# A change to a kernel

A Trainium2 kernel in Tile. Each change is traced through the code before it is run; then its result is given, and at the end why.

## The inputs

From the reference program:

~~~python
D_MODEL = 2048
BATCH = 1
SEQ = 512
DEPTH = 1
PLE_DIM = 256
HEAD_DIM = 128
ATTN_HEADS = 8
RET_HEADS = 8
ATTN_WIDTH = ATTN_HEADS * HEAD_DIM
RET_WIDTH = RET_HEADS * HEAD_DIM
MIX_WIDTH = ATTN_WIDTH + RET_WIDTH
IN_COLS = 3 * ATTN_WIDTH + 4 * RET_WIDTH
D_FF = -(-(8 * D_MODEL) // (3 * 256)) * 256
MOBA_BLOCK = 256
MOBA_TOPK = 3
MOBA_Q_CHUNK = 32
RET_CHUNK = 128
ROPE_THETA = 10000.0
RMS_EPS = 1e-6
NEG_INF = -1e30
kernel_name = "hymba_moba_retnet_hybrid_layer"
_drawn_inputs = setup_inputs
def setup_inputs(seed: int = 0) -> dict:
    key = jax.random.key(seed)
    ks = jax.random.split(key, 20)
    f32 = jnp.float32
    nrm = lambda k, shape, fan: jax.random.normal(k, shape, f32) * (fan ** -0.5)
    gain = lambda k, shape: 1.0 + 0.05 * jax.random.normal(k, shape, f32)
    return {
        "x": jax.random.normal(ks[0], (BATCH, SEQ, D_MODEL), f32),
        "p": jax.random.normal(ks[1], (DEPTH, BATCH, SEQ, PLE_DIM), f32),
        "g_mix": gain(ks[2], (DEPTH, D_MODEL)),
        "w_in": nrm(ks[3], (DEPTH, D_MODEL, IN_COLS), D_MODEL),
        "q_norm": gain(ks[4], (DEPTH, HEAD_DIM)),
        "k_norm": gain(ks[5], (DEPTH, HEAD_DIM)),
        "g_ret": gain(ks[6], (DEPTH, RET_WIDTH)),
        "w_o": nrm(ks[7], (DEPTH, MIX_WIDTH, D_MODEL), MIX_WIDTH),
        "g_ffn": gain(ks[8], (DEPTH, D_MODEL)),
        "w_gate": nrm(ks[9], (DEPTH, D_MODEL, D_FF), D_MODEL),
        "w_up": nrm(ks[10], (DEPTH, D_MODEL, D_FF), D_MODEL),
        "w_down": nrm(ks[11], (DEPTH, D_FF, D_MODEL), D_FF),
        "g_ple": gain(ks[12], (DEPTH, D_MODEL)),
        "w_ple_gate": nrm(ks[13], (DEPTH, D_MODEL, D_MODEL), D_MODEL),
        "b_ple_gate": 0.01 * jax.random.normal(ks[14], (DEPTH, D_MODEL), f32),
        "w_ple_proj": nrm(ks[15], (DEPTH, PLE_DIM, D_MODEL), PLE_DIM),
    }
def setup_inputs(seed=0):
    import zlib
    import numpy as np
    out = dict(_drawn_inputs(seed))
    spreads = {}
    factors = {'q_norm': 8.0, 'k_norm': 8.0, 'g_ret': 2.746, 'g_ple': 23.881, 'b_ple_gate': 200.0}
    for name, (base, spread) in spreads.items():
        noise = np.random.default_rng([zlib.crc32(name.encode()), seed]).standard_normal(out[name].shape)
        drawn = base * np.exp(spread * noise) if base else spread * noise
        out[name] = __import__('jax').numpy.asarray(drawn.astype(out[name].dtype))
    for name, factor in factors.items():
        out[name] = (out[name] * factor).astype(out[name].dtype)
    return out
~~~

## The kernel

This version passes the check below. Parts that the changes do not touch are left out, as marked.

~~~python
import math
from contextlib import ExitStack
import numpy as np
import concourse.bass as bass
import concourse.tile as tile
from concourse import mybir
from concourse._compat import with_exitstack
F32 = mybir.dt.float32
F32R = mybir.dt.float32r
BF16 = mybir.dt.bfloat16
AF = mybir.ActivationFunctionType
ALU = mybir.AluOpType
AX = mybir.AxisListType
P = 128
T = 512
D = 2048
NB = T // P
NC = D // P
NS = D // 512
HD = 128
NPAIR = 4
DFF = 5632
FS = DFF // 512
EPS = 1e-6
NEG = -1e30
# ... lines 26 to 44 stand in the diff
            nc.vector.tensor_tensor(L, src, H.bitcast(F32), op=ALU.subtract)
        else:
            nc.scalar.activation(H, src, AF.Copy, scale=scale)
            nc.vector.scalar_tensor_tensor(L, src, scale, H.bitcast(F32),
                                           op0=ALU.mult, op1=ALU.subtract)
    def weights(src, kc=2, first=None):
        pool = raw_pools[0]
        raw_pools.append(raw_pools.pop(0))
        raw = pool.tile([P, kc, 1024 // kc], F32, name="raw", tag="raw", bufs=2)
        wh = wp.tile([P, kc, 1024 // kc], F32R, name="wh", tag="wh")
        wl = wp.tile([P, kc, 1024 // kc], F32R, name="wl", tag="wl")
        for part in [slice(c, c + 1) for c in range(kc)] if first else [slice(0, kc)]:
            if first:
                first(part.start)
# ... lines 59 to 68 stand in the diff
        n = 1024 // kc
        accs = [bank() for _ in range(NB)]
        nch = kc * len(units)
        for u, src in enumerate(units):
            wh, wl = weights(src, kc, act if then is not None and u == 0 else None)
            ks = [act(u * kc + c) for c in range(kc)]
            for b in range(NB):
                for c in range(kc):
                    k = u * kc + c
                    aH, aL = ks[c]
                    mm3(accs[b][:, :n], aH[:, b * P:(b + 1) * P], aL[:, b * P:(b + 1) * P],
                        wh[:, c, :], wl[:, c, :], k == 0, k == nch - 1)
        if then is not None:
            then()
        for b in range(NB):
            evac(b, accs[b])
    def cols(units, act, evac, kc=2, late=1):
        nf = 8 // kc
        accs = [bank() for _ in range(nf)]
        nch = kc * len(units)
        groups = [[u] for u in range(len(units) - late)] + [list(range(len(units) - late, len(units)))]
        for group in groups:
            ws = [weights(units[u], kc) for u in group]
            for f in range(nf):
                for u, (wh, wl) in zip(group, ws):
                    for c in range(kc):
                        k = u * kc + c
                        aH, aL = act[k]
                        mm3(accs[f], wh[:, c, f * P:(f + 1) * P], wl[:, c, f * P:(f + 1) * P],
                            aH, aL, k == 0, k == nch - 1)
        for f in range(nf):
            evac(f, accs[f])
    def add_into_x(units_of, act, after=None):
        for n in range(NS):
            def evac(f, acc, n=n):
                k = 4 * n + f
                nc.vector.tensor_tensor(xt[k], acc, xt[k], op=ALU.add)
                if after is not None:
                    after(k)
            cols(units_of(n), act, evac)
    def gained(k, g):
        H = actp.tile([P, T], F32R, name="actH", tag="actH")
        L = actp.tile([P, T], F32R, name="actL", tag="actL")
        split(H, L, xt[k], g[:, k:k + 1])
        return H, L
    def squares(total, k, tmp):
        if k == 0:
            nc.scalar.activation(total, xt[k], AF.Square)
        else:
            nc.scalar.activation(tmp, xt[k], AF.Square)
            nc.vector.tensor_tensor(total, total, tmp, op=ALU.add)
    def power(dst, src, n):
        nc.gpsimd.tensor_tensor(dst, src, neghalf[:, :1].to_broadcast([P, n]), op=ALU.pow)
    def rms_of(src, parts, tmp, n, r):
        split(*parts, src)
        st = tp_p.tile([P, NB, P], F32, name="tp", tag="tp")
        for k, part in enumerate(parts):
            nc.tensor.matmul(st.rearrange("p b t -> p (b t)"), ones, part, start=k == 0, stop=k == 1)
        d = tmp.rearrange("p (b t) -> p b t", b=NB)
        nc.vector.tensor_tensor(d, st, ident[:, None, :].to_broadcast([P, NB, P]), op=ALU.mult)
        nc.vector.tensor_reduce(r, d, axis=AX.X, op=ALU.add)
        nc.vector.tensor_scalar(r, r, 1.0 / n, EPS, op0=ALU.mult, op1=ALU.add)
        power(r, r, NB)
    def over_partitions(r):
        tp = tp_p.tile([P, T], F32, name="tp", tag="tp")
        for b in range(NB):
            nc.tensor.transpose(tp[:, b * P:(b + 1) * P], r[:, b:b + 1].to_broadcast([P, P]), ident)
        return tp
    def norm_of(total, parts, r, bc):
        rms_of(total, parts, total, D, r)
        nc.scalar.activation(bc, over_partitions(r), AF.Copy)
    ident = consts.tile([P, P], F32)
    ones = consts.tile([P, P], F32R)
    neghalf = consts.tile([P, 1], F32)
    gm = consts.tile([P, NC], F32)
# ... lines 144 to 158 stand in the diff
    for _ in range(10):
        nc.tensor.matmul(idle, zeros[:, :P], zeros, start=True, stop=True)
    def rp_tile(name, shape=(P, T)):
        return ap.tile(list(shape), F32, name=name, tag="rp", bufs=4)
    def rm_tile(name, shape=(P, T)):
        return ap.tile(list(shape), F32, name=name, tag="rm", bufs=4)
    def two_rm():
        return [ap.tile([P, T], F32R, name="sqs", tag="rm", bufs=4) for _ in range(2)]
    def h_chunk(k):
        if k == len(hT):
            nc.sync.dma_start(xt[k], xT[k * P:(k + 1) * P, :])
            hT.append(gained(k, gm))
        return hT[k]
# ... lines 172 to 178 stand in the diff
        nc.sync.dma_start(ident, ident_c)
# ... lines 180 to 186 stand in the diff
                                        ap=[[0, P], [HD, 2], [1, HD]]))
        total = rm_tile("total")
        for k in range(NC):
            squares(total, k, rm_tile("sq"))
        norm_of(total, two_rm(), rstd1, bc1)
        nc.vector.tensor_tensor(rstd1sq, rstd1, rstd1, op=ALU.mult)
    def load_ropeT():
        t = ap.tile([P, 2, T], F32, name="ropeT", tag="rope")
        nc.sync.dma_start(t, ropeT_c)
        nc.vector.tensor_tensor(t, t, bc1[:, None, :].to_broadcast([P, 2, T]), op=ALU.mult)
        tab[0] = t
    def qk_pair():
        H = ap.tile([P, T], F32R, name="qkH", tag="qkH", bufs=4)
        L = ap.tile([P, T], F32R, name="qkL", tag="qkL", bufs=4)
        return H, L
    def v_of(i):
        vH = [ap.tile([P, 256], F32R, name="vH", tag="vH", bufs=4) for _ in range(NB)]
        vL = [ap.tile([P, 256], F32R, name="vL", tag="vL", bufs=4) for _ in range(NB)]
        rows([wv[i, u] for u in range(NC // 4)], h_chunk,
             lambda b, acc: split(vH[b], vL[b], acc[:, :256], rstd1[:, b:b + 1]), kc=4)
        return vH, vL
    def p_tiles():
        PH = ap.tile([P, 1664], F32R, name="PH", tag="PH")
        PL = ap.tile([P, 1664], F32R, name="PL", tag="PL")
        return PH, PL
    def weighted(v, ps, j):
        vH, vL = v
        PH, PL = ps
        hd = slice(j * HD, (j + 1) * HD)
        o = at_p.tile([P, T], F32, name="at", tag="at")
        for kb in range(NB):
            q0 = min(kb, 2) * P
            at = slice(384 * kb + q0, 384 * kb + T)
            mm3(o[:, q0:], vH[kb][:, hd], vL[kb][:, hd], PH[:, at], PL[:, at], kb == 0, kb == NB - 1)
        return o
    def mix_tiles():
        return (mixp.tile([P, T], F32R, name="mixH"), mixp.tile([P, T], F32R, name="mixL"))
    def qk_attn(i, then=None):
        made = []
        def evac(b, acc):
            z = rp_tile("z", (P, 2, 2, HD))
            a4 = acc.rearrange("p (s h d) -> p s h d", s=2, h=2)
            nc.vector.tensor_tensor(z, a4, gain[:, :, None, :].to_broadcast([P, 2, 2, HD]), op=ALU.mult)
            ms = stat.tile([P, 4], F32, name="ms")
            m = rm_tile("m", (P, 4, 2, HD // 2))
            for j in range(4):
                nc.scalar.activation(m[:, j].rearrange("p u e -> p (u e)"), acc[:, j * HD:(j + 1) * HD],
                                     AF.Square, accum_out=ms[:, j:j + 1])
            nc.vector.tensor_scalar(ms, ms, rstd1sq[:, b:b + 1], 1.0 / HD, op0=ALU.mult, op1=ALU.mult)
            nc.vector.tensor_scalar(ms, ms, EPS, None, op0=ALU.add)
            rs = stat.tile([P, 4], F32, name="rs")
            power(rs, ms, 4)
            nc.vector.tensor_scalar(rs, rs, rstd1[:, b:b + 1], None, op0=ALU.mult)
            z3 = z.rearrange("p s h d -> p (s h) d")
            zh = z.rearrange("p s h (u e) -> p (s h) u e", u=2)
            sn = tab[0][:, 1, b, :].rearrange("p (u e) -> p u e", u=2)
            for u in range(2):
                nc.gpsimd.tensor_tensor(m[:, :, u, :], zh[:, :, 1 - u, :],
                                        sn[:, u:u + 1, :].to_broadcast([P, 4, HD // 2]), op=ALU.mult)
            nc.vector.tensor_tensor(z3, z3, tab[0][:, 0, b:b + 1, :].to_broadcast([P, 4, HD]), op=ALU.mult)
            nc.vector.tensor_tensor(z3, z3, m.rearrange("p f u e -> p f (u e)"), op=ALU.add)
            nc.vector.tensor_tensor(z3, z3, rs[:, :, None].to_broadcast([P, 4, HD]), op=ALU.mult)
            made.append(z)
        rows([wqk[i, u] for u in range(NC // 2)], h_chunk, evac, then=then)
        return made
    def attend(z, v, j):
        got = []
        for s in range(2):
            tp = tp_p.tile([P, T], F32, name="tp", tag="tp")
            for b in range(NB):
                nc.tensor.transpose(tp[:, b * P:(b + 1) * P], z[b][:, s, j, :], ident)
            H, L = qk_pair()
            split(H, L, tp)
            got += [H, L]
        qH, qL, kH, kL = got
        PH, PL = p_tiles()
        nc.vector.tensor_scalar(PH[:, 1408:1536], ident, 0.0, None, op0=ALU.mult)
        nc.vector.tensor_scalar(PL[:, 1408:1536], ident, 0.0, None, op0=ALU.mult)
        for qb in range(NB):
# ... lines 266 to 268 left out
            s = at_p.tile([P, T], F32, name="at", tag="at")
# ... lines 270 to 279 left out
            tp = tp_p.tile([P, T], F32, name="tp", tag="tp")
# ... lines 281 to 283 left out
            split(blocks(PH), blocks(PL), tp[:, :nk].rearrange("p (k c) -> p k c", c=P))
        o = weighted(v, (PH, PL), j)
        mH, mL = mix_tiles()
        split(mH, mL, o)
        return mH, mL
    def qk_ret(i):
        made = []
        def evac(f, acc):
            z = rm_tile("zr")
            nc.scalar.activation(z, acc, AF.Copy)
            m = rm_tile("mr")
            half = HD // 2
            nc.scalar.dma_start(m[:half], z[half:])
            nc.scalar.dma_start(m[half:], z[:half])
            cs, sn = tab[0][:, 0, :], tab[0][:, 1, :]
            nc.vector.tensor_tensor(z, z, cs, op=ALU.mult)
            nc.vector.tensor_tensor(m, m, sn, op=ALU.mult)
            nc.vector.tensor_tensor(z, z, m, op=ALU.add)
            H, L = qk_pair()
            split(H, L, z)
            made.append((H, L))
        cols([wqk[i, u] for u in range(NC // 2)], hT, evac)
        return made
    def gate_of(i):
        sg = []
        def evac(f, acc):
            t = rp_tile("sg")
            nc.vector.tensor_tensor(t, acc, bc1, op=ALU.mult)
            nc.scalar.activation(t, t, AF.Silu)
            sg.append(t)
        cols([wg[i, u] for u in range(NC // 4)], hT, evac, kc=4)
        return sg
    def retain(qk, v, j, h):
        (qH, qL), (kH, kL) = qk[j], qk[2 + j]
        dec = ap.tile([P, P + T], F32, name="dec", tag="dec")
        nc.sync.dma_start(dec, decay_c[h])
        PH, PL = p_tiles()
        for kb in range(NB):
            q0 = min(kb, 2) * P
            n = T - q0
            d0 = P - (kb * P - q0)
            s = at_p.tile([P, T], F32, name="at", tag="at")
            k = slice(kb * P, (kb + 1) * P)
            mm3(s[:, :n], kH[:, k], kL[:, k], qH[:, q0:], qL[:, q0:], True, True)
            pf = ap.tile([P, T], F32, name="pt", tag="pt", bufs=2)
            nc.vector.tensor_tensor(pf[:, :n], s[:, :n], dec[:, d0:d0 + n], op=ALU.mult)
            at = slice(384 * kb + q0, 384 * kb + T)
            split(PH[:, at], PL[:, at], pf[:, :n])
        o = weighted(v, (PH, PL), j)
        sq = ap.tile([P, T], F32, name="pt", tag="pt", bufs=2)
        nc.scalar.activation(sq, o, AF.Square)
        r = rp_tile("r")
        nc.scalar.activation(r, o, AF.Copy, scale=gr[:, h:h + 1])
        rs = stat.tile([P, NB], F32, name="rs")
        rms_of(sq, two_rm(), sq, HD, rs)
        nc.vector.tensor_tensor(r, over_partitions(rs), r, op=ALU.mult)
        return r
    def gated(r, sg):
        nc.vector.tensor_tensor(r, r, sg, op=ALU.mult)
        mH, mL = mix_tiles()
        split(mH, mL, r)
        return mH, mL
    def out_proj(i, mix, after=None):
        add_into_x(lambda n: [w_o[i, n]], mix, after)
    qk, v = qk_attn(0, load_rest), v_of(0)
    mix = None
    for i in range(2 * NPAIR):
        attn = i < NPAIR
        if attn:
            made = [attend(qk, v, j) for j in range(2)]
        else:
            made = [retain(qk, v, j, 2 * (i - NPAIR) + j) for j in range(2)]
            sg = gate_of(i - NPAIR)
        if mix is not None:
            out_proj(i - 1, mix)
        if i + 1 < 2 * NPAIR:
            if i + 1 == NPAIR:
                load_ropeT()
# ... lines 362 to 442 stand in the diff
    inv_r = np.power(np.float32(10000.0), -np.linspace(0.0, 1.0, HD // 2, dtype=np.float32))
    rope = []
    for inv in (inv_a, inv_r):
        ang = (pos[:, None] * inv.astype(np.float32)[None, :]).astype(np.float64)
        c, s = np.cos(ang), np.sin(ang)
        rope.append(np.stack([np.concatenate([c, c], 1), np.concatenate([-s, s], 1)], 0))
    rel = np.arange(-P, T)[None, :] - np.arange(P)[:, None]
    g = 1.0 - 2.0 ** (-5.0 - np.arange(8))
    decay = np.where(rel[None] >= 0, g[:, None, None] ** np.maximum(rel, 0)[None], 0.0) * HD ** -0.5
    m = np.where(np.arange(P)[None, :] <= np.arange(P)[:, None], 0.0, NEG)
    f = lambda a: np.ascontiguousarray(a, dtype=np.float32)
    return {"ident_c": f(np.eye(P)),
            "rope_c": f(rope[0].reshape(2, NB, P, HD).transpose(2, 0, 1, 3)),
            "ropeT_c": f(rope[1].transpose(2, 0, 1)),
            "decay_c": f(decay), "mask_c": f(m)}
def _units(w, kc=2):
# ... lines 459 to 464 stand in the diff
    W = w_in[0]
    parts = [W[:, i * 1024:(i + 1) * 1024].reshape(D, NPAIR, 256) for i in range(7)]
    both = lambda a, b: c(np.concatenate([a, b], 2)).reshape(D, NPAIR * 512)
    aq, ak, av, rq, rk, rv, rg = parts
    col = lambda g: c(g.reshape(-1, P).T)
    return {
        "xT": c(x[0].T), "pT": c(p[0, 0].T), "g_mix": col(g_mix[0]),
        "wqk": np.concatenate([_units(both(aq, ak)), _units(both(rq, rk))], 0),
        "wv": np.concatenate([_units(c(av).reshape(D, 1024), 4), _units(c(rv).reshape(D, 1024), 4)], 0),
# ... lines 474 to 495 stand in the diff
~~~

## The check

Each version is built for the chip and then run in the instruction-level simulator with its race detector on. The run must end, and the outputs must be finite and agree with the reference within bounds. A version can fail by a data race, a semaphore race, a deadlock, NaN or inf, wrong values, a read of memory that it has not written, or a refusal by the build. The simulator fills memory that was never written with NaN and refuses most reads of bytes that still belong to an earlier tile. Tile gives a tile its slot at its first write; tiles of one tag take their slots in the order in which the code first writes them, while other ready work may be reordered; a deadlock over slots is found when the kernel is built.

## Change 1, to the kernel above

~~~diff
--- before.py
+++ after.py
@@ -26,19 +26,23 @@
 SCALE = 1.0 / math.sqrt(HD)
 @with_exitstack
 def layer_kernel(ctx, tc, xT, pT, g_mix, wqk, wv, wg, qk_norm, g_ret, w_o, g_ffn,
-                 w_gate, w_up, w_down, g_ple, w_pg, b_pg, w_pp,
-                 ident_c, rope_c, ropeT_c, decay_c, mask_c, outT):
+                 w_gu, w_dn, g_ple, w_pl, b_pg, w_pp,
+                 ident_c, rope_c, ropeT_c, decay_c, mask_c, out):
     nc = tc.nc
     PSUM = bass.MemoryType.PSUM
     consts = ctx.enter_context(tc.tile_pool(name="consts", bufs=1))
     stat = ctx.enter_context(tc.tile_pool(name="stat", bufs=4))
-    actp = ctx.enter_context(tc.tile_pool(name="actp", bufs=NC))
-    xp = ctx.enter_context(tc.tile_pool(name="xp", bufs=1))
-    wp = ctx.enter_context(tc.tile_pool(name="wp", bufs=3))
-    raw_pools = [ctx.enter_context(tc.tile_pool(name="rawp", bufs=2))]
-    acc_p = ctx.enter_context(tc.tile_pool(name="acc_p", bufs=4, space=PSUM))
     tp_p = ctx.enter_context(tc.tile_pool(name="tp_p", bufs=2, space=PSUM))
-    at_p = ctx.enter_context(tc.tile_pool(name="at_p", bufs=2, space=PSUM))
+    xp_ctx = ctx.enter_context(ExitStack())
+    mix_ctx = ctx.enter_context(ExitStack())
+    xp = xp_ctx.enter_context(tc.tile_pool(name="xp", bufs=1, side="right"))
+    actp = mix_ctx.enter_context(tc.tile_pool(name="actp", bufs=NC))
+    ap = mix_ctx.enter_context(tc.tile_pool(name="ap", bufs=1))
+    mixp = mix_ctx.enter_context(tc.tile_pool(name="mixp", bufs=3))
+    wp = mix_ctx.enter_context(tc.tile_pool(name="wp", bufs=3))
+    raw_pools = [mix_ctx.enter_context(tc.tile_pool(name="rawp", bufs=2))]
+    acc_p = mix_ctx.enter_context(tc.tile_pool(name="acc_p", bufs=4, space=PSUM))
+    at_p = mix_ctx.enter_context(tc.tile_pool(name="at_p", bufs=2, space=PSUM))
     def split(H, L, src, scale=None):
         if scale is None:
             nc.scalar.activation(H, src, AF.Copy)
@@ -59,10 +63,10 @@
             nc.sync.dma_start(raw[:, part], src[:, part])
             split(wh[:, part], wl[:, part], raw[:, part])
         return wh, wl
-    def mm3(o, aH, aL, bH, bL, start, stop):
-        nc.tensor.matmul(o, aH, bH, start=start, stop=False)
-        nc.tensor.matmul(o, aH, bL, start=False, stop=False)
-        nc.tensor.matmul(o, aL, bH, start=False, stop=stop)
+    def mm3(o, aH, aL, bH, bL, start, stop, goes_on=False):
+        nc.tensor.matmul(o, aH, bH, start=start, stop=False, skip_group_check=goes_on)
+        nc.tensor.matmul(o, aH, bL, start=False, stop=False, skip_group_check=goes_on)
+        nc.tensor.matmul(o, aL, bH, start=False, stop=stop, skip_group_check=goes_on)
     def bank():
         return acc_p.tile([P, T], F32, name="acc", tag="acc")
     def rows(units, act, evac, kc=2, then=None):
@@ -144,15 +148,11 @@
     gf = consts.tile([P, NC], F32)
     gp = consts.tile([P, NC], F32)
     gr = consts.tile([P, 8], F32)
-    bias = consts.tile([P, NC], F32)
     nc.vector.memset(neghalf, -0.5)
     nc.scalar.activation(ones, neghalf.to_broadcast([P, P]), AF.Copy, scale=-2.0)
     nc.scalar.dma_start(gm, g_mix)
     xt = [xp.tile([P, T], F32, name=f"x_{k}") for k in range(NC)]
     hT = []
-    mix_ctx = ExitStack()
-    mixp = mix_ctx.enter_context(tc.tile_pool(name="mixp", bufs=3))
-    ap = mix_ctx.enter_context(tc.tile_pool(name="ap", bufs=1))
     zeros = ap.tile([P, T], BF16, name="zeros", tag="pt", bufs=2)
     nc.vector.memset(zeros, 0.0)
     idle = at_p.tile([P, T], F32, name="at", tag="at")
@@ -172,7 +172,7 @@
     tab = [ap.tile([P, 2, NB, HD], F32, name="rope", tag="rope")]
     sides = ap.tile([P, 3, P], F32, name="sides", tag="dec")
     mask, gain = sides[:, 0, :], sides[:, 1:, :]
-    bc1 = stat.tile([P, T], F32, name="bc", tag="bc", bufs=1)
+    bc1 = ap.tile([P, T], F32, name="bc", tag="bc", bufs=1)
     rstd1 = stat.tile([P, NB], F32, name="rstd1", bufs=1)
     rstd1sq = stat.tile([P, NB], F32, name="rstd1sq", bufs=1)
     def load_rest():
@@ -180,7 +180,6 @@
         nc.sync.dma_start(gf, g_ffn)
         nc.sync.dma_start(gp, g_ple)
         nc.sync.dma_start(gr, g_ret)
-        nc.sync.dma_start(bias, b_pg)
         nc.sync.dma_start(tab[0], rope_c)
         nc.sync.dma_start(mask, mask_c)
         nc.sync.dma_start(gain, bass.AP(tensor=qk_norm.tensor, offset=qk_norm.offset,
@@ -362,81 +361,342 @@
             qk = qk_attn(i + 1) if i + 1 < NPAIR else qk_ret(i + 1)
             v = v_of(i + 1)
         mix = made if attn else [gated(made[j], sg[j]) for j in range(2)]
-    h2T = []
     total = rp_tile("total")
+    rstd2 = stat.tile([P, NB], F32, name="rstd2", bufs=1)
     def after2(k):
-        h2T.append(gained(k, gf))
         squares(total, k, rm_tile("sq"))
     out_proj(2 * NPAIR - 1, mix, after2)
-    bc = stat.tile([P, T], F32, name="bc", tag="bc", bufs=1)
-    norm_of(total, two_rm(), stat.tile([P, NB], F32, name="rs"), bc)
+    rms_of(total, two_rm(), total, D, rstd2)
     mix_ctx.close()
-    h3T = []
-    ep = ctx.enter_context(tc.tile_pool(name="ep", bufs=1))
-    rawp2 = ctx.enter_context(tc.tile_pool(name="rawp2", bufs=2))
-    total = ep.tile([P, T], F32)
-    pTH = [[ep.tile([P, T], F32R, name=f"p{k}{part}") for part in "HL"] for k in range(2)]
-    with tc.tile_pool(name="fp", bufs=1) as fp:
+    pool = lambda name, bufs, side="left", **kw: tc.tile_pool(name=name, bufs=bufs, side=side,
+                                                              reuse_waits="tile", **kw)
+    sp = ctx.enter_context(pool("sp", 1))
+    raw_ab = ctx.enter_context(pool("raw_ab", 4))
+    wq = ctx.enter_context(pool("wq", 3))
+    ev1 = ctx.enter_context(pool("ev1", 2))
+    chain = ctx.enter_context(pool("chain", 1, space=PSUM))
+    dram = ctx.enter_context(tc.tile_pool(name="dram", bufs=1, space=bass.MemoryType.DRAM))
+    late_pools = {}
+    ORDER = ["1", "5", "6", "3", "7", "2", "4"]
+    BANK = {"1": "X", "5": "Z", "6": "Y", "3": "Z", "7": "Y", "2": "X", "4": "Y"}
+    OPENS = "1564"
+    SOURCE = {"1": "11", "5": "11", "6": "11", "3": "22", "7": "12", "2": "21", "4": "11"}
+    QUARTER = {"3": (0, 1), "7": (1, 1), "2": (0, 0), "4": (1, 0)}
+    def sub(o, x, y):
+        nc.vector.tensor_tensor(o, x, y, op=ALU.subtract)
+    def plus(o, x, y):
+        nc.vector.tensor_tensor(o, x, y, op=ALU.add)
+    def factor_tiles():
+        return {p: sp.tile([P, 8, 2, 256], F32R, name="s" + p, tag="s" + p) for p in ORDER}
+    def ev_tile(tag, bufs=2, cols=T, name=None):
+        where = late_pools["ev2"] if tag in ("v", "e1", "e5", "o") else ev1
+        return where.tile([P, cols], F32, name=name or tag, tag=tag, bufs=bufs)
+    def factors(a0, a1, sink):
+        lo, hi = slice(0, 256), slice(256, 512)
+        s1, s2, s3, s4 = (ev_tile("t", 4, 256, name) for name in ("t1", "t2", "t3", "t4"))
+        made = {"1": a0[:, lo], "5": s1, "6": s2, "3": s4, "7": s3, "2": a1[:, lo], "4": a1[:, hi]}
+        first = {"5": lambda: sub(s1, a0[:, hi], a1[:, hi]), "6": lambda: sub(s2, a0[:, lo], s1),
+                 "3": lambda: sub(s4, a1[:, lo], s2), "7": lambda: sub(s3, a1[:, hi], s2)}
+        for p in ORDER:
+            if p in first:
+                first[p]()
+            H, L, end = sink(p)
+            split(H, L, made[p])
+            end()
+    def into(tiles, k):
+        return lambda p: (tiles[p][:, k, 0, :], tiles[p][:, k, 1, :], lambda: None)
+    def spill(where, k):
+        def sink(p):
+            o = late_pools["ev2"].tile([P, 2, 256], F32R, name="o", tag="o", bufs=4)
+            return o[:, 0, :], o[:, 1, :], lambda: later(1, lambda: nc.sync.dma_start(where[p][:, k].bitcast(F32), o.bitcast(F32)))
+        return sink
+    now = [0]
+    due = {}
+    steps = []
+    def later(n, fn):
+        due.setdefault(now[0] + n, []).append(fn)
+    class Group:
+        def __init__(self, src, units, tiles, evac, order=None, after=lambda p: None):
+            self.src, self.units, self.tiles, self.evac, self.after = src, units, tiles, evac, after
+            self.raw, self.bank, self.w, self.next, self.plains = {}, {}, {}, None, None
+            self.left = {p: len(units) for p in ORDER}
+            steps.extend((self, p, u) for p, u in
+                         (order or [(p, u) for p in ORDER for u in range(len(units))]))
+        def load(self, q, u):
+            where, tag = {"11": (raw_ab, "l1"), "12": (raw_ab, "bd")}.get(q) or (late_pools["raw_c"], "c")
+            t = where.tile([P, 2, T], F32, name="raw", tag=tag)
+            nc.sync.dma_start(t, self.src(int(q[0]) - 1, int(q[1]) - 1, self.units[u]))
+            self.raw[q, u] = t
+        def load_next(self, q, u):
+            n = len(self.units)
+            if q == "11" and self.plains:
+                for v in [u] + (list(range(u + 1, NS)) if u == n - 1 else []):
+                    self.plains[v].load()
+            elif self.next is not None:
+                m = len(self.next.units)
+                for v in [u] + (list(range(n, m)) if u == n - 1 else []):
+                    if v < m:
+                        self.next.load(q, v)
+        def add(self, p, u):
+            r = lambda q: self.raw[q, u]
+            if p == "5":
+                plus(r("11"), r("11"), r("12"))
+            elif p == "6":
+                plus(r("11"), r("11"), r("22"))
+            elif p == "7":
+                plus(r("12"), r("12"), r("22"))
+                self.load("21", u)
+            elif p == "4":
+                plus(r("11"), r("11"), r("21"))
+                self.load_next("22", u)
+        def extract(self, p, u):
+            wh = wq.tile([P, 2, T], F32R, name="wh", tag="wh")
+            wl = wq.tile([P, 2, T], F32R, name="wl", tag="wl")
+            split(wh, wl, self.raw[SOURCE[p], u])
+            self.w[p, u] = wh, wl
+            if p == "4":
+                self.load_next("11", u)
+            elif p == "7":
+                self.load_next("12", u)
+        def multiply(self, p, u):
+            wh, wl = self.w.pop((p, u))
+            k = BANK[p]
+            if p in OPENS and self.left[p] == len(self.units):
+                self.bank[k] = [chain.tile([P, T], F32, name=k + str(b), tag=k + str(b)) for b in range(2)]
+            first = p in OPENS and self.left[p] == len(self.units)
+            self.left[p] -= 1
+            last = self.left[p] == 0
+            for b in range(2):
+                at = slice(b * P, (b + 1) * P)
+                for c in range(2):
+                    s = self.tiles[p][:, 2 * u + c]
+                    mm3(self.bank[k][b], s[:, 0, at], s[:, 1, at], wh[:, c, :], wl[:, c, :],
+                        first and c == 0, last and c == 1, p in "237")
+            if last:
+                self.after(p)
+                self.evac(self, p)
+    class Plain:
+        def __init__(self, n):
+            self.n, self.then = n, None
+            steps.append((self, "p", 0))
+        def load(self):
+            self.raw = raw_ab.tile([P, 2, T], F32, name="raw", tag="l1")
+            nc.sync.dma_start(self.raw, w_pp[self.n])
+        def add(self, p, u):
+            pass
+        def extract(self, p, u):
+            self.wh = wq.tile([P, 2, T], F32R, name="wh", tag="wh")
+            self.wl = wq.tile([P, 2, T], F32R, name="wl", tag="wl")
+            split(self.wh, self.wl, self.raw)
+            self.then()
+        def multiply(self, p, u):
+            for b in range(NB):
+                o = tp_p.tile([P, T], F32, name="tp", tag="tp")
+                at = slice(b * P, (b + 1) * P)
+                for c in range(2):
+                    mm3(o, pTH[c][0][:, at], pTH[c][1][:, at], self.wh[:, c, :], self.wl[:, c, :],
+                        c == 0, c == 1)
+                t = ev_tile("g", 4, name="pp")
+                nc.scalar.activation(t, o, AF.Copy)
+                nc.sync.dma_start(ppd[b][:, self.n], t)
+    def evacuate(finish, ahead=None):
+        def evac(g, p):
+            X, Y, Z = (g.bank.get(k) for k in "XYZ")
+            quarter = QUARTER.get(p)
+            early = [ahead(*quarter, b) if quarter and ahead else None for b in range(2)]
+            def go():
+                if p == "1":
+                    g.e1 = [ev_tile("e1") for _ in range(2)]
+                elif p == "5":
+                    g.e5 = [ev_tile("e5") for _ in range(2)]
+                elif p == "6":
+                    g.v = [ev_tile("v") for _ in range(2)]
+                for b in range(2):
+                    if p == "1":
+                        nc.scalar.activation(g.e1[b], X[b], AF.Copy)
+                    elif p == "5":
+                        nc.scalar.activation(g.e5[b], Z[b], AF.Copy)
+                    elif p == "6":
+                        sub(g.v[b], Y[b], g.e1[b])
+                    elif p == "3":
+                        plus(g.v[b], Z[b], g.v[b])
+                        finish(*quarter, b, g.v[b], early[b])
+                    elif p == "7":
+                        sub(g.e1[b], Y[b], g.e1[b])
+                        plus(g.e5[b], g.e5[b], g.e1[b])
+                        finish(*quarter, b, g.e5[b], early[b])
+                    elif p == "2":
+                        finish(*quarter, b, X[b], early[b])
+                    elif p == "4":
+                        sub(g.e1[b], Y[b], g.e1[b])
+                        finish(*quarter, b, g.e1[b], early[b])
+            later(2, go)
+        return evac
+    KG = [8, 8, 6]
+    s_h2 = factor_tiles()
+    s_a = [{p: dram.tile([P, n, 2, 256], F32R, name=f"a{i}_{p}") for p in ORDER} for i, n in enumerate(KG)]
+    s_h3 = {p: dram.tile([P, 4, 2, 256], F32R, name=f"h3_{p}") for p in ORDER}
+    xd = [[dram.tile([P, NS, T], F32, name=f"x{i}_{b}") for b in range(NB)] for i in range(4)]
+    ppd = [dram.tile([P, NS, T], F32, name=f"pp_{b}") for b in range(NB)]
+    for i in range(NC // 2):
+        pair = []
+        for k in (2 * i, 2 * i + 1):
+            t = ev_tile("A")
+            nc.scalar.activation(t, xt[k], AF.Copy, scale=gf[:, k:k + 1])
+            pair.append(t)
+        factors(*pair, into(s_h2, i))
+    for n in range(NS):
+        for b in range(NB):
+            tp = tp_p.tile([P, T], F32, name="tp", tag="tp")
+            for f in range(4):
+                nc.tensor.transpose(tp[:, f * P:(f + 1) * P], xt[4 * n + f][:, b * P:(b + 1) * P], ident)
+            t = ev_tile("g", 4)
+            nc.scalar.activation(t, tp, AF.Copy)
+            nc.sync.dma_start(xd[0][b][:, n], t)
+    xp_ctx.close()
+    late_pools["raw_c"] = ctx.enter_context(pool("raw_c", 4, "right"))
+    late_pools["ev2"] = ctx.enter_context(pool("ev2", 2, "right"))
+    def to_factors(get, k0, sink, gain=None):
+        tps = []
+        for k in (k0, k0 + 1):
+            tp = tp_p.tile([P, T], F32, name="tp", tag="tp")
+            for b in range(NB):
+                nc.tensor.transpose(tp[:, b * P:(b + 1) * P], get(b)[:, k * P:(k + 1) * P], ident)
+            tps.append(tp)
+        a1 = ev_tile("A")
+        if gain is None:
+            nc.scalar.activation(a1, tps[1], AF.Copy)
+            factors(tps[0], a1, sink)
+        else:
+            a0 = ev_tile("A")
+            nc.scalar.activation(a0, tps[0], AF.Copy, scale=gain(k0))
+            nc.scalar.activation(a1, tps[1], AF.Copy, scale=gain(k0 + 1))
+            factors(a0, a1, sink)
+    def swiglu(j):
+        kg = min(j // 4, 2)
+        act = {}
+        def finish(th, nh, b, part, _):
+            tb = 2 * th + b
+            if nh == 1:
+                act[tb] = part
+                return
+            s = ev_tile("g", 4) if th == 0 else part
+            nc.scalar.activation(s, part, AF.Silu, scale=rstd2[:, tb:tb + 1])
+            a = act[tb]
+            nc.vector.scalar_tensor_tensor(a, a, rstd2[:, tb:tb + 1], s, op0=ALU.mult, op1=ALU.mult)
+            if tb == 3:
+                for u in range(2):
+                    sink = spill(s_a[kg], 2 * (j - 4 * kg) + u)
+                    later(1 + 2 * u, lambda u=u, sink=sink: to_factors(lambda b: act[b], 2 * u, sink))
+        return evacuate(finish)
+    split_order = [(p, u) for us in ((0, 1), (2, 3)) for p in "156" for u in us] + \
+                  [(p, u) for p in "3724" for u in range(4)]
+    def reload(tiles, where, n, wait={}):
+        def go(p):
+            tiles[p] = sp.tile([P, 8, 2, 256], F32R, name="s" + p, tag="s" + p)
+            nc.sync.dma_start(tiles[p][:, :n].bitcast(F32), where[p].bitcast(F32))
+        return lambda p: later(wait[p], lambda: go(p)) if p in wait else go(p)
+    s_d = [{}, {}, {}]
+    groups = [Group(lambda kh, nh, u, j=j: w_gu[j, kh, nh, u], range(4), s_h2, swiglu(j),
+                    split_order if j == 0 else None,
+                    reload(s_d[0], s_a[0], KG[0]) if j == FS - 1 else lambda p: None) for j in range(FS)]
+    ssq = stat.tile([P, NB, NS], F32, name="ssq", bufs=1)
+    rstd3 = stat.tile([P, NB], F32, name="rstd3", bufs=1)
+    s_e = {}
+    def down(kg, n):
+        outs = {}
+        def ahead(th, nh, b):
+            t = ev_tile("g", 4, name="xin")
+            nc.sync.dma_start(t, xd[kg][2 * th + b][:, 2 * n + nh])
+            return t
+        def finish(th, nh, b, part, t):
+            tb = 2 * th + b
+            s = 2 * n + nh
+            o = t if (th, nh) == (0, 0) else part
+            plus(o, part, t)
+            later(1, lambda: nc.sync.dma_start(xd[kg + 1][tb][:, s], o))
+            if kg < 2:
+                return
+            sq = ev_tile("A", name="sq")
+            nc.scalar.activation(sq, o, AF.Square, accum_out=ssq[:, tb, s:s + 1])
+            outs[tb, nh] = o
+            if len([k for k in outs if k[1] == nh]) < NB:
+                return
+            for u in range(2):
+                k = 4 * n + 2 * nh + u
+                sink = spill(s_h3, k) if n == 0 else into(s_e, k)
+                later((1 if n == 0 or nh == 0 else 6) + 2 * u, lambda u=u, sink=sink: to_factors(
+                    lambda b: outs[b, nh], 2 * u, sink, lambda c: gp[:, 4 * s + c:4 * s + c + 1]))
+            if n == 1 and nh == 0:
+                nc.vector.tensor_reduce(rstd3, ssq, axis=AX.X, op=ALU.add)
+                nc.vector.tensor_scalar(rstd3, rstd3, 1.0 / D, EPS, op0=ALU.mult, op1=ALU.add)
+                power(rstd3, rstd3, NB)
+        return evacuate(finish, ahead)
+    first = [0, 4, 8, 11]
+    for kg in range(3):
+        for n in range(2):
+            after = lambda p: None
+            if n == 1:
+                after = reload(s_d[kg + 1], s_a[kg + 1], KG[kg + 1]) if kg < 2 else reload(s_e, s_h3, 4, {"1": 4, "5": 1})
+            groups.append(Group(lambda kh, nh, u, n=n: w_dn[n, kh, nh, u], range(first[kg], first[kg + 1]),
+                                s_d[kg], down(kg, n), None, after))
+    pTH = []
+    bias_t = []
+    def load_p():
         for k in range(2):
-            raw = fp.tile([P, T], F32, name="praw", tag="t", bufs=3)
+            raw = ev_tile("A")
             nc.sync.dma_start(raw, pT[k * P:(k + 1) * P, :])
+            pTH.append([late_pools["ev2"].tile([P, T], F32R, name="pT", tag="o", bufs=4) for _ in range(2)])
             split(*pTH[k], raw)
-        def after3(k):
-            h3T.append(gained(k, gp))
-            squares(total, k, ep.tile([P, T], F32, name="sq", bufs=2))
-        def down(s, aT):
-            add_into_x(lambda n: [w_down[2 * s + u, n] for u in range(2)], aT,
-                       after3 if s == FS - 1 else None)
-        prev = None
-        for s in range(FS):
-            sil, aT = [], []
-            if s == 1:
-                raw_pools.append(rawp2)
-            def gate_evac(f, acc):
-                t = fp.tile([P, T], F32, name="t", tag="t", bufs=3)
-                nc.vector.tensor_tensor(t, acc, bc, op=ALU.mult)
-                g = fp.tile([P, T], F32, name="sil", tag="sil", bufs=4)
-                nc.scalar.activation(g, t, AF.Silu)
-                nc.gpsimd.tensor_tensor(g, g, bc, op=ALU.mult)
-                sil.append(g)
-            def up_evac(f, acc):
-                a = fp.tile([P, T], F32, name="a", tag="t", bufs=3)
-                nc.vector.tensor_tensor(a, acc, sil[f], op=ALU.mult)
-                H = fp.tile([P, T], F32R, name="aH", tag="aH", bufs=8)
-                L = fp.tile([P, T], F32R, name="aL", tag="aL", bufs=8)
-                split(H, L, a)
-                aT.append((H, L))
-            cols([w_gate[s, u] for u in range(NC // 2)], h2T, gate_evac)
-            cols([w_up[s, u] for u in range(NC // 2)], h2T, up_evac)
-            if prev is not None:
-                down(*prev)
-            prev = (s, aT)
-        down(*prev)
-    bc3 = ep.tile([P, T], F32)
-    with tc.tile_pool(name="op", bufs=1) as op:
-        for n in range(NS):
-            pp = []
-            def pp_evac(f, acc):
-                t = op.tile([P, T], F32, name="pp", tag="pp", bufs=5)
-                nc.scalar.activation(t, acc, AF.Copy)
-                pp.append(t)
-            def gate_evac(f, acc, n=n):
-                k = 4 * n + f
-                t = op.tile([P, T], F32, name="gt", tag="gt", bufs=3)
-                step = 256 if k == NC - 1 else T
-                for s in range(0, T, step):
-                    q = slice(s, s + step)
-                    nc.vector.tensor_tensor(t[:, q], acc[:, q], bc3[:, q], op=ALU.mult)
-                    nc.scalar.activation(t[:, q], t[:, q], AF.Sigmoid, bias=bias[:, k:k + 1])
-                    nc.vector.tensor_tensor(t[:, q], t[:, q], pp[f][:, q], op=ALU.mult)
-                    nc.vector.tensor_tensor(t[:, q], t[:, q], xt[k][:, q], op=ALU.add)
-                    nc.sync.dma_start(outT[k * P:(k + 1) * P, q], t[:, q])
-            cols([w_pp[n]], pTH, pp_evac)
-            if n == 0:
-                norm_of(total, [op.tile([P, T], F32R, name="sqs", bufs=2) for _ in range(2)],
-                        stat.tile([P, NB], F32, name="rs"), bc3)
-            cols([w_pg[n, u] for u in range(NC // 2)], h3T, gate_evac,
-                 late=2 if n == NS - 1 else 1)
+    def load_bias():
+        for s in range(NS):
+            t = ev_tile("o", 4, name="bias")
+            nc.sync.dma_start(t, bass.AP(tensor=b_pg.tensor, offset=b_pg.offset + s * T, ap=[[0, P], [1, T]]))
+            bias_t.append(t)
+    plains = [Plain(n) for n in range(NS)]
+    def gate(n):
+        def ahead(th, nh, b):
+            tb, s = 2 * th + b, 2 * n + nh
+            t = [ev_tile("g", 4, name="xin"), ev_tile("g", 4, name="pp")]
+            nc.sync.dma_start(t[0], xd[3][tb][:, s])
+            nc.sync.dma_start(t[1], ppd[tb][:, s])
+            return t
+        def finish(th, nh, b, part, t):
+            tb, s = 2 * th + b, 2 * n + nh
+            o = ev_tile("A", name="y") if (th, nh) == (0, 0) else part
+            nc.vector.scalar_tensor_tensor(o, part, rstd3[:, tb:tb + 1], bias_t[s], op0=ALU.mult, op1=ALU.add)
+            nc.scalar.activation(o, o, AF.Sigmoid)
+            nc.vector.tensor_tensor(o, o, t[1], op=ALU.mult)
+            plus(o, o, t[0])
+            nc.sync.dma_start(out[tb * P:(tb + 1) * P, s * T:(s + 1) * T], o)
+        return evacuate(finish, ahead)
+    for n in range(2):
+        groups.append(Group(lambda kh, nh, u, n=n: w_pl[n, kh, nh, u], range(4), s_e, gate(n),
+                            split_order if n == 0 else None))
+    for a, b in zip(groups, groups[1:]):
+        a.next = b
+    groups[-3].plains = plains
+    for n, pl in enumerate(plains):
+        pl.then = lambda n=n: groups[-2].load("11", n)
+    for q in ("11", "12", "22"):
+        for u in range(4):
+            groups[0].load(q, u)
+    p_at = steps.index((groups[-3], "7", 0))
+    b_at = steps.index((groups[-2], "3", 0))
+    i = -3
+    while i < len(steps) or due:
+        now[0] = i
+        if i == p_at:
+            load_p()
+        if i == b_at:
+            load_bias()
+        for n, act in ((3, "add"), (2, "extract"), (0, "multiply")):
+            if 0 <= i + n < len(steps):
+                g, p, u = steps[i + n]
+                getattr(g, act)(p, u)
+        for fn in due.pop(i, []):
+            fn()
+        i += 1
 def _constants():
     pos = np.arange(T, dtype=np.float32)
     inv_a = np.power(np.float32(10000.0), -np.arange(0, HD, 2, dtype=np.float32) / np.float32(HD))
@@ -459,6 +719,9 @@
     n = 1024 // kc
     K, N = w.shape
     return np.ascontiguousarray(w.reshape(K // (kc * P), kc, P, N // n, n).transpose(3, 0, 2, 1, 4))
+def _quarters(w):
+    K, N = w.shape
+    return np.ascontiguousarray(w.reshape(K // 512, 2, 2, P, N // 1024, 2, 512).transpose(4, 2, 5, 0, 3, 1, 6))
 def _layout(x, p, g_mix, w_in, q_norm, k_norm, g_ret, w_o, g_ffn, w_gate, w_up,
             w_down, g_ple, w_ple_gate, b_ple_gate, w_ple_proj):
     c = np.ascontiguousarray
@@ -474,22 +737,22 @@
         "wg": _units(c(rg).reshape(D, 1024), 4),
         "qk_norm": np.stack([q_norm[0], k_norm[0]]), "g_ret": col(g_ret[0]),
         "w_o": c(_units(w_o[0]).transpose(1, 0, 2, 3, 4)), "g_ffn": col(g_ffn[0]),
-        "w_gate": _units(w_gate[0]), "w_up": _units(w_up[0]),
-        "w_down": c(_units(w_down[0]).transpose(1, 0, 2, 3, 4)), "g_ple": col(g_ple[0]),
-        "w_pg": _units(w_ple_gate[0]), "b_pg": col(b_ple_gate[0]),
+        "w_gu": _quarters(np.stack([w_gate[0].reshape(D, FS, 512), w_up[0].reshape(D, FS, 512)], 2).reshape(D, -1)),
+        "w_dn": _quarters(w_down[0]), "g_ple": col(g_ple[0]),
+        "w_pl": _quarters(w_ple_gate[0]), "b_pg": c(b_ple_gate[0]),
         "w_pp": c(_units(w_ple_proj[0])[:, 0]),
     }
 def kernel(**inputs):
     import concourse.bacc as _bacc
     from concourse.bass_utils import run_bass_kernel_spmd as _run
     arrays = _layout(**{k: np.asarray(v) for k, v in inputs.items()}) | _constants()
-    nc = _bacc.Bacc("TRN2", target_bir_lowering=False, num_devices=1)
+    nc = _bacc.Bacc("TRN2", target_bir_lowering=False, num_devices=1, dynamic_dma_scratch_size=1024)
     args, feeds = {}, {}
     for name, a in arrays.items():
         feeds[f"in_{name}"] = a
         args[name] = nc.dram_tensor(f"in_{name}", a.shape, mybir.dt.from_np(a.dtype), kind="ExternalInput").ap()
-    o = nc.dram_tensor("out_0", (D, T), F32, kind="ExternalOutput").ap()
+    o = nc.dram_tensor("out_0", (T, D), F32, kind="ExternalOutput").ap()
     with tile.TileContext(nc, schedule_with_timeline_sim=True) as tc:
-        layer_kernel(tc, **args, outT=o)
+        layer_kernel(tc, **args, out=o)
     r = _run(nc, [feeds], core_ids=[0])
-    return np.ascontiguousarray(r.results[0]["out_0"].reshape(D, T).T)[None]
+    return np.ascontiguousarray(r.results[0]["out_0"].reshape(T, D))[None]
~~~

### Trace

1. The diff, in order.
 - Pools: `xp` moves to `side="right"`. `actp`, `ap`, `mixp`, `wp`, `rawp`, `acc_p` and `at_p` go under `mix_ctx`.
 - `mm3` gains `goes_on`.
 - `bias` is dropped and `bc1` moves to `ap`.
 - The FFN and gate become seven-product groups over PSUM tags X, Y, Z. They use DRAM tiles `s_a`, `s_h3`, `xd`, `ppd` and SBUF tags `s*`, `l1`, `bd`, `c`, `wh`, `wl`, `t`, `A`, `g`, `v`, `e1`, `e5`, `o`.
 - A step loop issues add, extract and multiply.
 - `_quarters`, the layouts, a 1024 scratch size and a `(T, D)` output follow.

2. Weight layout. `reshape(K//512, 2, 2, P, N//1024, 2, 512).transpose(4,2,5,0,3,1,6)` gives [n, kh, nh, u, p, c, 512] with k = 512u + 256c + 128kh + p. Activation tile index 2u+c holds the chunk pair (4u+2c, 4u+2c+1), so kh is chunk parity on both sides. `w_gu` has N = 11264, hence 11 groups, nh=0 gate and nh=1 up. `w_dn` has 2 x 11 units, `w_pl` 2 x 4. These match.

3. Is the algebra right? Factors: s1=A21-A22, s2=A11-A21+A22, s4=A12-s2, s3=A22-s2=A21-A11. The weight adds give 5: B11+B12, 6: plus B22, 3: B22, 7: B12+B22, 2: B21, 4: all four.
 - X = P1+P2 = C11.
 - Z+v = P5+P3+P6-P1 = A11B12+A12B22 = C12.
 - Y(6,7)-P1 = A22(B11+B12+B22)-A21B11. Adding P5 gives A21B12+A22B22 = C22.
 - P4 minus that same value gives A21B11+A22B21 = C21.
 `QUARTER` agrees with each.

4. In-place raw sums. With n units, `extract("1",u)` is traced at s-2 and `add("5",u)` at s+n-3. For n=4 that is s+1, for n=3 it is s, and for `split_order` (n=2) it is s-1. Always after. `add("7",u)` reads 22 for the last time, then loads 21 into tag `c`: four slots, one freed per unit. `extract("3",u)` precedes it. `load_next` from 3 units to 4 adds unit 3; from 4 to 3 it stops at `v < m`. Plains take `l1` after `extract("4",u)`, and gate 0 takes it after each plain's extract.

5. PSUM. `tp` has 2 banks and `chain` 6, all 8. X holds P1, is copied to `e1` two steps after P1's last multiply, then P2 continues with start false. In `split_order`, (5,3) at i gives its evacuation at i+2, after multiply (6,3), and (3,0) is i+3. Y is read after 6 at +2, while 7 starts at +5 (or +4 with three units). P4 reopens Y at least 4 steps after the last P7, whose read is at +2. The PSUM page of the Trainium skill says the written bits persist until a later `first_mm` and that a flagless matmul then adds, so the resumed banks keep their sums. Engine reads between them are dependencies that Tile tracks.

6. Operands. Each DVE op has at most one PSUM input: `sub(s1, a0, a1)` has `a1` in SBUF, `plus(v, Z, v)` and `plus(t, X, t)` likewise. In the changed code GpSimd only does `power` on SBUF. DMAs touch no PSUM, and both sides of the F32R copies are bitcast to F32, so there is no cast on the sync queue.

7. Slots across groups. In down(2,0) to down(2,1), `e1` tiles of the old group are read by `to_factors` at steps 2 and 4, while new `e1` tiles are first written at step 2+2=4. Which is first in `due[4]`? The factor call is appended at iteration 1 (old evacuation, `later(3)`), the new evacuation at iteration 2. Old readers come first, so no wait cycle exists there.

8. Tag `g` near the plains. Let i be the last P7 of down(2,1). P2's two `xin` tiles become `outs` until i+11. P4's two are taken at i+6 and freed by the `plus` at i+8. Plains at i+7..i+10 write 4 `g` tiles each, plus `tp` tiles. Could they block the transposes that free `outs`? Two slots come free from P4's `xin`, needing only Y and `e1`. The plains cycle through those two, and the free pool does not require rotation. The transposes follow.

9. Tag `o` has 4 slots, while one spill call writes 7 tiles and defers each DMA by a step. The fifth write waits for a DMA that depends only on the first split. It is ready work for the scheduler, so there is no cycle. `load_p` takes all 4 at step 12 of down(2,1); the last spill DMA is at step 5. `load_bias` takes them after the plains.

10. DRAM and `s_e`. `s_h3` spills are traced at steps 3 and 5 of down(2,1); reloads of "1" come at 2+4=6, "5" at 5+1=6, "6" at 8. Earlier reloads would miss chunk 3; these do not. Chunks 6,7 enter `s_e` at i+8 and i+10, chunks 4,5 at i+9 and i+11; gate 0 first reads unit 2 at i+17. All seven `s_e` tiles exist by i+6. `ssq` columns 0..3 are all written before the reduce. `s_a` uses 8, 8, 6 chunks, and `2*(j-4*kg)+u` reaches 7, 7, 5. `xd[kg+1]` is written before down(kg+1) reads it, and `ppd` before the gate reads it.

11. Space in bytes.
 - Left: sp 7x16384=114688, raw_ab 32768, wq 24576, ev1 4096+4096+8192=16384.
 - Right: raw_c 16384, ev2 4096x3+8192=20480.
 - Sum 225280. Consts 512+512+32+64x3+32=1280; stat 128x4+32x4+64=704. Total 227264.
 The SBUF page gives 224 KiB = 229376 before scratch; less 1024 that is 228352, leaving about 1,000. It fits, if the scratch argument is counted in bytes per partition. Before `xp_ctx.close()` the right side holds 32768, which is smaller.

12. Norm scaling. `rstd2[:, tb]` is per token on partitions, matching [token, column] results. Silu takes it as scale, and `up` multiplies by it once. The gate uses `rstd3` and a row-broadcast bias from the raw `b_pg`. The output is written as (T, D) and returned unchanged.

13. Weighing. No step finds a wrong producer, index or cycle. The riskiest access is the old `e1` read at step 4 against the new `e1` write; it is closed by the append order in `due`. What remains open is the thin space margin and builder behaviour for `reuse_waits` and for F32R tiles refilled by DMA, which the Trainium skill does not decide. The forecast is a pass.

Verdict before the run: it passes the check (chance of passing: 75 in 100).

### Result

The version passed the check. It also gave the right result on a Trainium2 chip.

## Why change 1 passed

A near version produced NaN or inf:

~~~text
NonfiniteError: h3_1_7963 has 131072 nan elements, 50%
~~~

From that version to this one:

~~~diff
--- before.py
+++ after.py
@@ -592,9 +592,9 @@
     split_order = [(p, u) for us in ((0, 1), (2, 3)) for p in "156" for u in us] + \
                   [(p, u) for p in "3724" for u in range(4)]
-    def reload(tiles, where, n):
-        def after(p):
+    def reload(tiles, where, n, wait={}):
+        def go(p):
             tiles[p] = sp.tile([P, 8, 2, 256], F32R, name="s" + p, tag="s" + p)
             nc.sync.dma_start(tiles[p][:, :n].bitcast(F32), where[p].bitcast(F32))
-        return after
+        return lambda p: later(wait[p], lambda: go(p)) if p in wait else go(p)
     s_d = [{}, {}, {}]
     groups = [Group(lambda kh, nh, u, j=j: w_gu[j, kh, nh, u], range(4), s_h2, swiglu(j),
@@ -638,5 +638,5 @@
             after = lambda p: None
             if n == 1:
-                after = reload(s_d[kg + 1], s_a[kg + 1], KG[kg + 1]) if kg < 2 else reload(s_e, s_h3, 4)
+                after = reload(s_d[kg + 1], s_a[kg + 1], KG[kg + 1]) if kg < 2 else reload(s_e, s_h3, 4, {"1": 4, "5": 1})
             groups.append(Group(lambda kh, nh, u, n=n: w_dn[n, kh, nh, u], range(first[kg], first[kg + 1]),
                                 s_d[kg], down(kg, n), None, after))
~~~

The easiest place to break is the handover through the DRAM tiles `s_h3`. Count iterations from the first step of the last down group, where each product takes three.

The previous group's product "4" evacuates at 1. For `n == 0, nh == 0`, `later(1 ... + 2 * u, ...)` then runs `to_factors` for chunks 0 and 1 at 2 and 4. `spill` defers each store by one more, to 3 and 5.

Product "1" ends at 2. Product "5" ends at 5, and its `after` call runs inside `multiply`, ahead of `due.pop(i, [])`. With `return after` and no wait, the reload of "1" is therefore written at 2, before both stores. The reload of "5" is written before its chunk 1 store.

Tile orders conflicting accesses as the code writes them, so a load written first reads what is there: never-written memory, which the simulator fills with NaN. The message fits exactly. `h3_1` holds 128 x 4 x 2 x 256 = 262144 elements, and two of its four chunks are 131072, or 50%.

`{"1": 4, "5": 1}` moves both reloads to 6, after the last store at 5. Product "6" ends at 8 and needs no wait. The deciding rule, write before read in traced order, comes from the code and the checker's NaN fill.

The trace in hindsight. The forecast was right. Step 10 decided it: it placed the stores at 3 and 5 and the reloads at 6, 6 and 8. One phrase there is false: "Earlier reloads would miss chunk 3". By `k = 4 * n + 2 * nh + u` with `n == 0, nh == 0`, the late chunks are 0 and 1; chunk 3 is stored well before. An undelayed reload of "1" misses both, and one of "5" misses chunk 1.

Step 13 ranked the `e1` reuse as riskiest; the near version broke at the `s_h3` reload that step 10 had closed. Step 8's words on slot rotation and step 11's reading of the scratch size rested on builder behaviour. The pass settles that the kernel fits and builds, and that `reuse_waits` and the DMA-refilled F32R tiles are accepted.

To carry over. When deferred callbacks spill to a DRAM tile and a later group reloads it, tabulate the iteration of every store and every reload, per product and chunk. Include whether a call made inside the step runs before that iteration's deferred list.
